# A change to a kernel

A Trainium2 kernel in Tile. Each change is traced through the code before it is run; then its result is given, and at the end why.

## The inputs

From the reference program:

~~~python
D_MODEL = 1024
BATCH = 1
SEQ = 2048
DEPTH = 1
DEC_BATCH = 8
DEC_SEQ = 8
PAST_LEN = 16384
PAGE_SIZE = 128
D_MIX = 2 * D_MODEL
W_POOL = D_MIX // 2
W_LRU = D_MIX - W_POOL
POOL_WINDOWS = (2, 4, 8, 16)
N_POOL_GROUPS = 4
POOL_GROUP = W_POOL // N_POOL_GROUPS
POOL_BUF = 15
LRU_HEADS = 8
LRU_HEAD_DIM = W_LRU // LRU_HEADS
CONV_WIDTH = 4
CONV_BUF = CONV_WIDTH - 1
LRU_C = 8.0
NORM_EPS = 1e-6
D_IN = 2 * W_POOL + 2 * W_LRU
kernel_name = "hymba_pool_rglru_decoder_step"
_drawn_inputs = setup_inputs
def setup_inputs(seed: int = 0) -> dict:
    key = jax.random.key(seed)
    ks = jax.random.split(key, 20)
    f32 = jnp.float32
    a0 = jax.random.uniform(ks[15], (DEPTH, W_LRU), f32, 0.9, 0.999)
    a_base = a0 ** (1.0 / LRU_C)
    return {
        "x_prompt": jax.random.normal(ks[0], (BATCH, SEQ, D_MODEL), f32),
        "x_sample": jax.random.normal(ks[1], (DEC_BATCH, DEC_SEQ, D_MODEL), f32),
        "state_pool": jax.random.normal(ks[2], (DEPTH, DEC_BATCH, POOL_BUF, W_POOL), f32),
        "state_conv": jax.random.normal(ks[3], (DEPTH, DEC_BATCH, CONV_BUF, W_LRU), f32),
        "state_lru": 0.5 * jax.random.normal(ks[4], (DEPTH, DEC_BATCH, W_LRU), f32),
        "norm_pre": 1.0 + 0.1 * jax.random.normal(ks[5], (DEPTH, D_MODEL), f32),
        "norm_post": 1.0 + 0.1 * jax.random.normal(ks[6], (DEPTH, D_MODEL), f32),
        "w_in": jax.random.normal(ks[7], (DEPTH, D_MODEL, D_IN), f32) * D_MODEL ** -0.5,
        "pool_w": jax.random.normal(ks[8], (DEPTH, N_POOL_GROUPS, POOL_GROUP, POOL_GROUP), f32) * POOL_GROUP ** -0.5,
        "pool_scale": 1.0 + 0.1 * jax.random.normal(ks[9], (DEPTH, W_POOL), f32),
        "conv_w": jax.random.normal(ks[10], (DEPTH, CONV_WIDTH, W_LRU), f32) * CONV_WIDTH ** -0.5,
        "conv_b": 0.02 * jax.random.normal(ks[11], (DEPTH, W_LRU), f32),
        "lru_wa": jax.random.normal(ks[12], (DEPTH, LRU_HEADS, LRU_HEAD_DIM, LRU_HEAD_DIM), f32) * LRU_HEAD_DIM ** -0.5,
        "lru_ba": 0.02 * jax.random.normal(ks[13], (DEPTH, W_LRU), f32),
        "lru_wx": jax.random.normal(ks[14], (DEPTH, LRU_HEADS, LRU_HEAD_DIM, LRU_HEAD_DIM), f32) * LRU_HEAD_DIM ** -0.5,
        "lru_bx": 0.02 * jax.random.normal(ks[16], (DEPTH, W_LRU), f32),
        "lru_lam": jnp.log(a_base) - jnp.log1p(-a_base),
        "w_out": jax.random.normal(ks[17], (DEPTH, D_MIX, D_MODEL), f32) * D_MIX ** -0.5,
    }
def setup_inputs(seed=0):
    import zlib
    import numpy as np
    out = dict(_drawn_inputs(seed))
    spreads = {}
    factors = {'lru_ba': 8.0, 'lru_bx': 7.673}
    for name, (base, spread) in spreads.items():
        noise = np.random.default_rng([zlib.crc32(name.encode()), seed]).standard_normal(out[name].shape)
        drawn = base * np.exp(spread * noise) if base else spread * noise
        out[name] = __import__('jax').numpy.asarray(drawn.astype(out[name].dtype))
    for name, factor in factors.items():
        out[name] = (out[name] * factor).astype(out[name].dtype)
    return out
~~~

## The kernel

This version passes the check below. Parts that the changes do not touch are left out, as marked.

~~~python
import math
from contextlib import ExitStack
import numpy as np
import concourse.bass as bass
import concourse.tile as tile
from concourse import mybir
from concourse._compat import with_exitstack
F32 = mybir.dt.float32
F32R = mybir.dt.float32r
I32 = mybir.dt.int32
AF = mybir.ActivationFunctionType
ALU = mybir.AluOpType
P = 128
D = 1024
KT = D // P
T_P = 2048
N_S, S_S = 8, 8
T_ALL = T_P + N_S * S_S
CW = 426
CHUNKS = [(s, min(s + CW, T_ALL)) for s in range(0, T_ALL, CW)]
NCH = len(CHUNKS)
LAST = NCH - 1
XO = 16
XR = [(s - (XO if e == T_ALL else 0), e) for s, e in CHUNKS]
assert all(b - a <= CW for a, b in XR)
PW = T_P - CHUNKS[LAST][0]
PB = 15
CB = 3
# ... lines 29 to 35 stand in the diff
NH = 8
NBLK = 16
EPS = 1e-6
LOG2E = 1.4426950408889634
LN2_HI = 0.693359375
LN2_LO = -2.12194440e-4
ROUND = 12582912.0
PIECE = 512
# ... lines 44 to 51 stand in the diff
MS_AT = 7
@with_exitstack
def hymba_kernel(
# ... lines 55 to 62 left out
    w_out: bass.AP,
# ... lines 64 to 72 left out
):
    nc = tc.nc
    sb = ctx.enter_context(tc.tile_pool(name="sb", bufs=1))
    ps = ctx.enter_context(tc.tile_pool(name="ps", bufs=4, space=bass.MemoryType.PSUM))
    def t_tile(name, dtype=F32):
        return sb.tile([P, TW], dtype, tag="t", bufs=T_BUFS, name=name)
    def e_tile(name):
        return sb.tile([P, EW], F32, tag="e", bufs=E_BUFS, name=name)
    def raw_tile(name):
        return sb.tile([P, 512], F32, tag="raw", bufs=RAW_BUFS, name=name)
    def half_tile(name, dtype=F32R):
        return sb.tile([P, 2, 4 * P], dtype, tag="whl", bufs=8, name=name)
    def z_psum(name):
        return ps.tile([P, 512], F32, tag="z", bufs=4, name=name)
    def s_psum(name):
        return ps.tile([P, 512], F32, tag="s", bufs=4, name=name)
    def split(hi, lo, src, hi_eng, lo_eng):
        if hi_eng is nc.scalar:
            hi_eng.copy(out=hi, in_=src)
        else:
            hi_eng.tensor_copy(out=hi, in_=src)
        lo_eng.tensor_tensor(out=lo, in0=src, in1=hi.bitcast(F32), op=ALU.subtract)
# ... lines 95 to 108 left out
    def softplus4():
        lam = parT[:, C_LAM:C_LAM + NH]
        V = nc.vector
# ... lines 112 to 114 left out
        V.tensor_scalar(out=m, in0=lam, scalar1=-1.0, scalar2=0.0, op0=ALU.mult, op1=ALU.max)
        V.scalar_tensor_tensor(out=z, in0=lam, scalar=-1.0, in1=lam, op0=ALU.mult, op1=ALU.max)
        V.tensor_scalar(out=n, in0=z, scalar1=LOG2E, scalar2=126.0, op0=ALU.mult, op1=ALU.min)
        V.tensor_scalar(out=n, in0=n, scalar1=ROUND, scalar2=-ROUND, op0=ALU.add, op1=ALU.add)
        V.scalar_tensor_tensor(out=r, in0=n, scalar=LN2_HI, in1=z, op0=ALU.mult, op1=ALU.subtract)
        V.scalar_tensor_tensor(out=r, in0=n, scalar=LN2_LO, in1=r, op0=ALU.mult, op1=ALU.add)
        V.tensor_scalar(out=r, in0=r, scalar1=-1.0, scalar2=None, op0=ALU.max)
        V.tensor_scalar(out=q, in0=r, scalar1=1.0 / math.factorial(8), scalar2=None, op0=ALU.mult)
        for i in range(7, 0, -1):
            V.scalar_tensor_tensor(out=q, in0=q, scalar=1.0 / math.factorial(i), in1=r, op0=ALU.add, op1=ALU.mult)
        V.tensor_scalar(out=n, in0=n, scalar1=-1.0, scalar2=127.0, op0=ALU.mult, op1=ALU.add)
        V.tensor_copy(out=n8, in_=n)
        V.tensor_scalar(out=n8, in0=n8, scalar1=23, scalar2=None, op0=ALU.logical_shift_left)
        V.scalar_tensor_tensor(out=e, in0=q, scalar=1.0, in1=n8.bitcast(F32), op0=ALU.add, op1=ALU.mult)
        V.tensor_scalar(out=q, in0=e, scalar1=2.0, scalar2=None, op0=ALU.add)
        V.reciprocal(out=q, in_=q)
        V.tensor_tensor(out=e, in0=e, in1=q, op=ALU.mult)
        V.tensor_tensor(out=r, in0=e, in1=e, op=ALU.mult)
        V.tensor_scalar(out=q, in0=r, scalar1=1.0 / 15, scalar2=None, op0=ALU.mult)
        for i in range(6, 0, -1):
            V.scalar_tensor_tensor(out=q, in0=q, scalar=1.0 / (2 * i + 1), in1=r, op0=ALU.add, op1=ALU.mult)
        V.scalar_tensor_tensor(out=q, in0=q, scalar=1.0, in1=e, op0=ALU.add, op1=ALU.mult)
        V.scalar_tensor_tensor(out=q, in0=q, scalar=2.0, in1=m, op0=ALU.mult, op1=ALU.add)
        V.tensor_scalar(out=lam4, in0=q, scalar1=4.0, scalar2=None, op0=ALU.mult)
    mixed = tc.dram_tile([P, NBLK, T_ALL], F32, name="mixed")
    def load_w(blk):
        t = []
        for h in range(2):
            r = raw_tile(f"wr{blk}_{h}")
            nc.sync.dma_start(out=r, in_=w_in[blk, :, 512 * h:512 * (h + 1)])
            t.append(half_tile(f"w{blk}_{h}"))
            split(t[h][:, 0, :], t[h][:, 1, :], r, nc.scalar, nc.gpsimd)
        return t
    def load_small(src, n, name):
        r = raw_tile(name + "r")
        nc.sync.dma_start(out=r[:, :n], in_=src)
        return split_small(r, n, name)
    def split_small(r, n, name):
# ... lines 153 to 158 stand in the diff
    xraw = [None] * NCH
    def load_x(c, k0, k1):
        lo, hi = XR[c]
        W = hi - lo
        if xraw[c] is None:
            xraw[c] = half_slot(f"xr{c}", F32)
        dst = xraw[c][:, k0 * W:k1 * W].rearrange("p (k t) -> p k t", t=W)
        return nc.sync.dma_start(out=dst, in_=xt[:, k0:k1, lo:hi])
    def x_part(c, k):
        lo, hi = XR[c]
        W = hi - lo
        if xraw[c] is not None:
            return xraw[c][:, k * W:(k + 1) * W]
        t = raw_tile(f"x{c}_{k}")[:, :W]
        nc.sync.dma_start(out=t, in_=xt[:, k, lo:hi])
        return t
    def mean_sq(c, acc):
        ms = s_psum(f"ms{c}")[:, :XR[c][1] - XR[c][0]]
        nc.tensor.matmul(ms, lhsT=ones, rhs=acc, start=True, stop=True)
        return ms
    def rsqrt_table(ms, r, preload=True):
        if preload:
            nc.scalar.preload_act_table_set("natural_log_exp_and_others")
        nc.scalar.activation(out=r, in_=ms, func=AF.Ln, scale=1.0 / D, bias=epsT)
        nc.scalar.activation(out=r, in_=r, func=AF.Exp, scale=-0.5)
    def rsqrt_newton(acc, ms, r):
        V = nc.vector
        V.scalar_tensor_tensor(out=acc, in0=ms, scalar=D * EPS, in1=r, op0=ALU.add, op1=ALU.mult)
        V.scalar_tensor_tensor(out=acc, in0=acc, scalar=-0.5 / D, in1=r, op0=ALU.mult, op1=ALU.mult)
        V.scalar_tensor_tensor(out=r, in0=acc, scalar=1.5, in1=r, op0=ALU.add, op1=ALU.mult)
    def normalise(c, r, lo_engs, squares={}):
        W = XR[c][1] - XR[c][0]
        if xn[c] is None:
            xn[c] = half_slot(f"xh{c}", F32R), half_slot(f"xl{c}", F32R)
        los = []
        def lo():
            if los:
                p, src = los.pop(0)
                lo_part(c, p, src, lo_engs[p.start // W * len(lo_engs) // KT])
        for k in range(KT):
            src = x_part(c, k)
            last = nc.vector.scalar_tensor_tensor(
                out=src, in0=src, scalar=col(C_NP, k), in1=r, op0=ALU.mult, op1=ALU.mult)
            n = 1 if xraw[c] is None or (c == 1 and k < 2) else 2
            if n == 1 or k % 2:
                k0 = k + 1 - n
                if n == 2:
                    src = xraw[c][:, k0 * W:(k + 1) * W]
# ... lines 207 to 215 left out
        eng.tensor_tensor(out=xn[c][1][:, p], in0=src, in1=xn[c][0][:, p].bitcast(F32), op=ALU.subtract)
# ... lines 217 to 221 left out
    def z_k(out, w, c, k, ext=False):
        W = XR[c][1] - XR[c][0]
        o = 0 if ext or c < LAST else XO
        wh, wl = w_k(w, k)
# ... lines 226 to 229 left out
    def z_matmul(w, c, name, ext=False):
        lo, hi = XR[c] if ext else CHUNKS[c]
# ... lines 232 to 237 left out
        for i, (wh, wl, ah, al) in enumerate(terms):
# ... lines 239 to 243 left out
    def hist_tile(name):
        return sb.tile([P, 16], F32, tag="hist", bufs=4, name=name)
    def pool_evac(blk, j, c, Z, hist, rs):
        E = e_tile(f"e{blk}_{c}")
        W = CHUNKS[c][1] - CHUNKS[c][0]
# ... lines 249 to 274 left out
    def pool_window(blk, g, c, E):
        w = WINDOWS[g]
        L = PB + CW if c < LAST else PB + PW + N_S * SP_ST
        src, sh = E, 1
        cur = None
        while sh < w:
            dst = (t_tile if g == 0 and c < LAST else e_tile)(f"s{blk}_{c}_{sh}")
            last = 2 * sh == w
            first = PB if last else 2 * sh - 1
# ... lines 284 to 286 left out
            src, sh = dst, 2 * sh
        S = src
        d = t_tile(f"d{blk}_{c}")
        W = CHUNKS[c][1] - CHUNKS[c][0]
# ... lines 291 to 317 left out
    def pool_mm(g, c, ds, sgs, pw):
        Ys = []
        for j in range(2):
            Y = s_psum(f"y{2 * g + j}_{c}")[:, :CHUNKS[c][1] - CHUNKS[c][0]]
# ... lines 322 to 324 left out
            Ys.append(Y)
        return Ys
    def pool_out(g, c, sgs, Ys):
        lo, hi = CHUNKS[c]
        for j in range(2):
# ... lines 330 to 332 left out
            stores.append(nc.sync.dma_start(out=mixed[:, blk, lo:hi], in_=sgs[j]))
    def load_pw(g):
        return load_small(pool_w[g], 512, f"pw{g}")
    def fold_load(g, q):
        r = raw_tile(f"wt{g}_{q}")
        nc.sync.dma_start(out=r, in_=w_pt[g, q])
        h = sb.tile([P, EW], F32R, tag="e", bufs=E_BUFS, name=f"wth{g}_{q}")[:, :512]
        l = sb.tile([P, 512], F32R, tag="raw", bufs=RAW_BUFS, name=f"wtl{g}_{q}")
        split(h, l, r, nc.scalar, nc.gpsimd)
        return h, l
    def fold_mm(g, q, hr, pw):
        F = s_psum(f"f{g}_{q}")
# ... lines 345 to 347 left out
                (hr[0][:, o[i]:o[i] + P], hr[1][:, o[i]:o[i] + P],
                 pw[:, 0, 256 * i:256 * (i + 1)], pw[:, 1, 256 * i:256 * (i + 1)]) for i in range(2)])
        t = wA[q]
# ... lines 351 to 356 stand in the diff
            nc.sync.dma_start(out=r, in_=w_in[blk, :, 512 * h:512 * (h + 1)])
            split(t[h][:, 0, :], t[h][:, 1, :], r, nc.scalar, nc.gpsimd)
    def pool_direct(g, c, ds, sgs):
        lo, hi = CHUNKS[c]
        for j in range(2):
# ... lines 362 to 364 left out
            stores.append(nc.sync.dma_start(out=mixed[:, blk, lo:hi], in_=sgs[j]))
    def pool_tail(g, c, ds, sgs, pw):
        pool_out(g, c, sgs, pool_mm(g, c, ds, sgs, pw))
    def conv_stage(b, c, U, hist):
        W = CHUNKS[c][1] - CHUNKS[c][0]
        E = e_tile(f"u{b}_{c}")
        n = W if c < LAST else W_LRU_LAST
        if c < LAST:
            nc.scalar.copy(out=E[:, CB:CB + W], in_=U)
        else:
            nc.scalar.copy(out=E[:, CB:CB + PW], in_=U[:, :PW])
            nc.scalar.copy(
# ... lines 377 to 385 left out
        xs = e_tile(f"xs{b}_{c}")[:, :n]
        nc.scalar.activation(
            out=xs, in_=U if c < LAST else E[:, CB:CB + n], func=AF.Identity,
# ... lines 389 to 411 left out
        I = s_psum(f"i{b}_{c}")[:, :n]
# ... lines 413 to 443 left out
    def lru_out(b, c, h, sg):
        lo, hi = CHUNKS[c]
        W = hi - lo
        if c < LAST:
            nc.gpsimd.tensor_tensor(out=sg, in0=sg, in1=h, op=ALU.mult)
        else:
# ... lines 450 to 453 left out
            s3 = sg[:, PW:W].rearrange("p (s t) -> p s t", t=S_S)
            nc.gpsimd.tensor_tensor(out=s3, in0=s3, in1=seq8(h, PW, SC_ST, CB, S_S), op=ALU.mult)
    def lru_store(s):
        b, c = STEPS[s]
        lo, hi = CHUNKS[c]
        nc.sync.dma_start(out=mixed[:, 8 + b, lo:hi], in_=S[s]["sg"])
    V, G, A = nc.vector, nc.gpsimd, nc.scalar
# ... lines 461 to 471 left out
        (eng.copy if eng is A else eng.tensor_copy)(out=wt[b][h][:, 0, :], in_=w_src(b, h))
    def w_lo(b, h, eng):
        eng.tensor_tensor(out=wt[b][h][:, 1, :], in0=w_src(b, h), in1=wt[b][h][:, 0, :].bitcast(F32), op=ALU.subtract)
# ... lines 475 to 477 left out
        V.tensor_scalar(out=xg[k], in0=x_part(0, k), scalar1=col(C_NP, k), scalar2=None, op0=ALU.mult)
    def x_hi(k):
        A.copy(out=xn[0][0][:, k * CW:(k + 1) * CW], in_=xg[k])
    def x_lo(k, eng):
        p = slice(k * CW, (k + 1) * CW)
        eng.tensor_tensor(out=xn[0][1][:, p], in0=xg[k], in1=xn[0][0][:, p].bitcast(F32), op=ALU.subtract)
    sqt = {}
    def square(c, k0, k1):
        A.activation(out=sqt[c][:, k0 * CW:k1 * CW], in_=xraw[c][:, k0 * CW:k1 * CW], func=AF.Square)
    def fold(c, eng, acc, ns):
        W = XR[c][1] - XR[c][0]
# ... lines 489 to 496 left out
    with tc.manual_schedule():
# ... lines 498 to 560 left out
        for eng, o in ((G, 0), (V, half)):
# ... lines 562 to 602 left out
        def sums(c, eng):
            acc = t_tile(f"xa{c}")[:, :XR[c][1] - XR[c][0]]
# ... lines 605 to 619 left out
        SQUARES = {3: (0, 1), 5: (2, 3)}
# ... lines 621 to 626 left out
        LO_ENGS = {2: [V], 3: [V, G, V, G], 4: [V, G]}
        for c in range(1, NCH):
            n = c + 1 if c < LAST else None
            W = CHUNKS[c][1] - CHUNKS[c][0]
# ... lines 631 to 640 left out
            def rsqrt():
                ms = mean_sq(n, accs[n])
# ... lines 643 to 659 left out
            else:
# ... lines 661 to 666 left out
                if c == 2:
                    add_parts()
                    parts = [square_part(k) for k in range(4, KT)]
                    add_parts()
                if n and c not in WIN_LATE:
                    ds.append(pool_window(0, 0, c, E[0]))
                for k in range(KT):
# ... lines 674 to 678 left out
            if n:
                last = normalise(n, r, LO_ENGS[n], SQUARES if c == 1 else {})
            if c == 1:
                silus()
            while len(ds) < 2:
                ds.append(pool_window(len(ds), 0, c, E[len(ds)]))
# ... lines 685 to 689 left out
            Zg.append(gate(1))
# ... lines 691 to 693 left out
            if c == 2:
                normalise(0, r0, [G])
# ... lines 696 to 698 left out
                pool_out(0, c, sgs, Ys)
            pend = (0, c, ds, sgs, pw0)
    for q in range(1, 4):
# ... lines 702 to 710 stand in the diff
                for j in range(2):
                    blk = 2 * g + j
                    Z = z_matmul(wA[2 * j:2 * j + 2] if c == LAST else wA + [j], c, f"v{blk}_{c}", c == LAST)
                    if c == LAST and g + 1 == NG:
                        wv.append(load_w(16 + 8 * j))
                    E, prevE[j] = pool_evac(blk, j, c, Z, prevE[j], None)
                    ds.append(pool_window(blk, g, c, E))
            def gate_blocks():
                for j in range(2):
# ... lines 720 to 723 left out
                    sg = t_tile(f"sg{blk}_{c}")[:, :W]
                    nc.scalar.activation(out=sg, in_=Z, func=AF.Silu)
                    sgs.append(sg)
# ... lines 727 to 744 left out
    late = sb.tile([P, LATE], F32, tag="late", bufs=1, name="late")
# ... lines 746 to 748 left out
    ol = late[:, 472:544].rearrange("p (b t) -> p b t", b=NH)
    with tc.issue_after(stores[-1].ins):
        nc.sync.dma_start(out=stc, in_=st_conv)
# ... lines 752 to 804 stand in the diff
            nc.sync.dma_start(out=r, in_=w_in[blk, :, 512 * h:512 * (h + 1)])
            return r
        def work(r, lo_eng):
            t = half_tile(f"w{blk}_{h}")
            box.setdefault(blk, []).append(t)
            split(t[:, 0, :], t[:, 1, :], r, nc.scalar, lo_eng)
        return load, work
    def gate_w_job(b):
        def load():
            r = raw_tile(f"lw{b}")[:, :256]
            nc.sync.dma_start(out=r, in_=lru_w[b])
            return r
        def work(r, lo_eng):
# ... lines 818 to 829 stand in the diff
        js = [[], [], [], [], []]
        if b == 0:
            js[0].append(gate_w_job(0))
        if b + 1 < NH:
            js[0].append(gate_w_job(b + 1))
            js[1].append(w_job(17 + b, 0, w_box))
            js[2].append(w_job(17 + b, 1, w_box))
# ... lines 837 to 862 stand in the diff
        b, c = STEPS[s]
        t = S[s]
        t["h"], t["nh"] = lru_scan(b, c, *t["rgv"], S[s - 1]["nh"] if c else None)
# ... lines 866 to 868 left out
    def gate_sg(s):
        b, c = STEPS[s]
        W = CHUNKS[c][1] - CHUNKS[c][0]
        sg = t_tile(f"lsg{b}_{c}")[:, :W]
        nc.scalar.activation(out=sg, in_=S[s]["G"], func=AF.Sigmoid)
        S[s]["sg"] = sg
    def gate_sg_mul(s):
        nc.vector.tensor_tensor(out=S[s]["sg"], in0=S[s]["sg"], in1=S[s]["G"], op=ALU.mult)
    def recip(s):
        v = S[s]["rgv"][2]
        nc.vector.reciprocal(out=v, in_=v)
    def gates(s):
        b, c = STEPS[s]
        t = S[s]
        R, I = gate_matmuls(b, c, *t["x"])
        t["rgv"] = lru_gates(b, c, t["xs"], R, I)
    lws = None
    V, G = nc.vector, nc.gpsimd
    def sqrt(s):
        r = S[s]["rgv"][0]
        nc.scalar.activation(out=r, in_=r, func=AF.Sqrt)
    with tc.manual_schedule():
        for s, (b, c) in enumerate(STEPS):
            t = S[s] = {}
            last_b = b == NH - 1
# ... lines 894 to 900 stand in the diff
                lws = sb.tile([P, 2, 512], F32R, tag="sw", bufs=1, name="lws")
            if s % 2 == 0:
                for i in range(max(s - 3, 0), s - 1):
                    sqrt(i)
            if s >= 3:
                tail_scan(s - 3)
# ... lines 907 to 916 stand in the diff
            t["nh_u"], t["xs"] = conv_stage(b, c, U, S[s - 1]["nh_u"] if c else None)
            if s >= 1:
                gates(s - 1)
                recip(s - 1)
            t["x"] = conv_split(b, c, t["xs"])
# ... lines 922 to 1047 stand in the diff
_OUTS = [
    ((T_ALL, D), "float32"),
    ((8, P, N_S + 1, PB), "float32"),
# ... lines 1051 to 1053 left out
def _lay_out(inp):
    f = {k: np.asarray(v) for k, v in inp.items()}
    x = np.concatenate([f["x_prompt"].reshape(T_P, D), f["x_sample"].reshape(N_S * S_S, D)], axis=0)
    xt = x.T.reshape(KT, P, T_ALL).transpose(1, 0, 2)
    w_in = f["w_in"][0].reshape(KT, P, 32, P).transpose(2, 1, 0, 3).reshape(32, P, KT * P)
    w_pt = f["w_in"][0][:, :D].T.reshape(NG, 2, P, 4, 256).transpose(0, 3, 2, 1, 4).reshape(NG, 4, P, 512)
# ... lines 1060 to 1066 left out
    norm_post = np.broadcast_to(f["norm_post"][0], (P, D))
    st_pool = f["state_pool"][0].transpose(2, 0, 1).reshape(8, P, N_S, PB)
    st_conv = f["state_conv"][0].transpose(2, 0, 1).reshape(NH, P, N_S, CB).transpose(1, 0, 2, 3)
    st_lru = f["state_lru"][0].transpose(1, 0).reshape(NH, P, N_S).transpose(1, 0, 2)
    return dict(xt=xt, x=x, w_in=w_in, w_pt=w_pt, pool_w=pool_w, lru_w=lru_w, w_out=f["w_out"][0], par=par,
                norm_post=norm_post, st_pool=st_pool, st_conv=st_conv, st_lru=st_lru)
# ... lines 1073 to 1079 stand in the diff
        arrays[f"in_{name}"] = a
        args.append(nc.dram_tensor(f"in_{name}", a.shape, mybir.dt.from_np(a.dtype), kind="ExternalInput").ap())
    for i, (shape, dtype) in enumerate(_OUTS):
        args.append(nc.dram_tensor(f"out_{i}", shape, mybir.dt.from_np(np.dtype(dtype)), kind="ExternalOutput").ap())
# ... lines 1084 to 1087 left out
    y_p = y[:T_P].reshape(1, T_P, D)
    y_s = y[T_P:].reshape(N_S, S_S, D)
    op = op.transpose(2, 3, 0, 1).reshape(N_S + 1, PB, D)
    oc = oc.reshape(P, NH, N_S + 1, CB).transpose(2, 3, 1, 0).reshape(N_S + 1, CB, D)
    ol = ol.transpose(2, 1, 0).reshape(N_S + 1, D)
# ... lines 1093 to 1095 left out
~~~

## The check

Each version is built for the chip and then run in the instruction-level simulator with its race detector on. The run must end, and the outputs must be finite and agree with the reference within bounds. A version can fail by a data race, a semaphore race, a deadlock, NaN or inf, wrong values, a read of memory that it has not written, or a refusal by the build. The simulator fills memory that was never written with NaN and refuses most reads of bytes that still belong to an earlier tile. Tile gives a tile its slot at its first write; tiles of one tag take their slots in the order in which the code first writes them, while other ready work may be reordered; a deadlock over slots is found when the kernel is built. The race detector takes semaphore waits and drains, with what follows from them, as order. Queue order serves between TensorE's matmuls and transposes, except in the row-tile case below; on another engine it does not order a compute instruction's write after an earlier compute instruction's read, whatever the distance. It also counts as data races, when nothing orders them, two engines on one PSUM bank and 32-partition quadrant, reads included; two matmuls from different row tiles of one tiling mode into one bank and quadrant; and two Pool instructions in which different Q7 cores both read or both write the same 16 partitions, the cores being counted from each operand's start partition. A wait on an engine's compute instruction covers its earlier compute instructions. Most reads of SBUF or PSUM bytes last written under another tensor's name are refused, padding included.

## Change 1, to the kernel above

~~~diff
--- before.py
+++ after.py
@@ -29,7 +29,7 @@
 SP_ST = PB + S_S
 SC_ST = CB + S_S
 W_LRU_LAST = PW + N_S * SC_ST
-TW = max(PB + CW, W_LRU_LAST)
+TW = max(PB + CW, W_LRU_LAST, 512)
 EW = max(PB + CW, PB + PW + N_S * SP_ST, 512)
 NG = 4
 WINDOWS = (2, 4, 8, 16)
@@ -44,8 +44,9 @@
 C_SCALE, C_CW, C_CB, C_BA, C_BX, C_LAM, C_NP = 0, 8, 40, 48, 56, 64, 72
 N_PAR = 80
 WIN_LATE = (3,)
-N_STAGE = 4
-STAGE_FROM = 17
+T3, T1, T2, T4 = range(4)
+PER_SLOT = KT * CW // (2 * PIECE)
+N_PAIR = T_P // (2 * P)
 LATE = 544
 MS0_AT = 9
 MS1_AT = 5
@@ -153,6 +154,10 @@
         t = sb.tile([P, 2, 512], F32R, tag="sw", bufs=1, name=name)
         split(t[:, 0, :n], t[:, 1, :n], r[:, :n], nc.scalar, nc.gpsimd)
         return t
+    wtd = tc.dram_tile([P, 4, KT, PIECE], F32, name="wtd")
+    s2d = tc.dram_tile([P, N_PAIR, 2, PIECE], F32, name="s2d")
+    def tp_tile(name):
+        return sb.tile([P, 512], F32, tag="tp", bufs=4, name=name)
     def half_slot(name, dtype):
         return sb.tile([P, KT * CW], dtype, tag="xn", bufs=2 * NCH, name=name)
     xn = [None] * NCH
@@ -351,6 +356,24 @@
         split(t[:, 0, :], t[:, 1, :], F, nc.scalar, nc.vector)
     def fold_q(g, q, pw):
         fold_mm(g, q, fold_load(g, q), pw)
+    def w_combos():
+        for k in range(KT):
+            r = {}
+            for i, j in ((0, 0), (1, 1), (0, 1), (1, 0)):
+                r[i, j] = tp_tile(f"wo{k}_{i}{j}")
+                nc.sync.dma_start(
+                    out=r[i, j], in_=w_out[(8 * i + k) * P:(8 * i + k + 1) * P, PIECE * j:PIECE * (j + 1)])
+            def sub(j, o, a, b):
+                nc.vector.tensor_tensor(out=o, in0=a, in1=b, op=ALU.subtract)
+                nc.sync.dma_start(out=wtd[:, j, k, :], in_=o)
+            yield
+            sub(T1, r[0, 0], r[0, 1], r[0, 0])
+            yield
+            sub(T3, r[0, 1], r[1, 1], r[0, 1])
+            yield
+            sub(T2, r[1, 1], r[1, 1], r[0, 0])
+            yield
+            sub(T4, r[1, 0], r[1, 0], r[1, 1])
     def load_in(t, blk):
         for h in range(2):
             r = raw_tile(f"wr{blk}_{h}")
@@ -702,9 +725,12 @@
         fold_q(1, q, pw)
     for j in range(2):
         load_in(wB[2 * j:2 * j + 2], 10 + j)
+    combos = w_combos()
     for g in range(1, NG):
         prevE = [None, None]
         for c in range(NCH):
+            for _ in range(3):
+                next(combos, None)
             W = CHUNKS[c][1] - CHUNKS[c][0]
             ds, sgs = [], []
             def values():
@@ -752,53 +778,8 @@
         nc.sync.dma_start(out=stl, in_=st_lru)
     with tc.issue_after(last.ins):
         softplus4()
-    staged = [0]
-    def stage_tile(name):
-        staged[0] += 1
-        if staged[0] > STAGE_FROM and staged[0] % 3 == 0:
-            return half_tile(name, F32)[:, 0, :]
-        return raw_tile(name)
-    pieces = {}
-    per_slot = (KT * CW) // PIECE
-    todo = [(k, h) for k in range(NBLK) for h in range(2)]
-    main, rest = todo[:per_slot * NCH], todo[per_slot * NCH:]
-    rest = [(k, h, q) for (k, h) in rest for q in range(2)]
-    assert len(rest) <= NCH
-    wo = [None] * NCH
-    def piece_job(s, i, k, h, q=None):
-        n = PIECE if q is None else PIECE // 2
-        off = 0 if q is None else q * n
-        def load():
-            r = stage_tile(f"wo{k}_{h}_{off}")[:, :n]
-            nc.sync.dma_start(out=r, in_=w_out[k * P:(k + 1) * P, h * PIECE + off:h * PIECE + off + n])
-            return r
-        def work(r, lo_eng):
-            if wo[s] is None:
-                wo[s] = half_slot(f"wh{s}", F32R), half_slot(f"wl{s}", F32R)
-            ap = [w[:, i * PIECE:i * PIECE + n] for w in wo[s]]
-            split(ap[0], ap[1], r, nc.scalar, lo_eng)
-            pieces.setdefault((k, h), []).append((off, n, ap))
-        return load, work
     TILES = [(s, min(s + P, T_ALL)) for s in range(0, T_ALL, P)]
-    SHORT, SHORT_AT, TAIL = len(TILES) - 1, 8, 256
-    mt = {}
-    def mixed_job(i, q, e):
-        lo, hi = TILES[i]
-        n = hi - lo
-        def load():
-            r = raw_tile(f"mr{i}_{q}_{e}").rearrange("p (b t) -> p b t", t=P)[:, :, :n]
-            b0 = 8 * q + 4 * e
-            nc.sync.dma_start(out=r, in_=mixed[:, b0:b0 + 4, lo:hi])
-            return r
-        def work(r, lo_eng):
-            t = mt[i, 2 * q + e] = half_tile(f"m{i}_{2 * q + e}")
-            hi3 = t[:, 0, :].rearrange("p (b t) -> p b t", t=P)
-            if n < P:
-                lo3 = hi3[:, :, n:2 * n]
-            else:
-                lo3 = t[:, 1, :].rearrange("p (b t) -> p b t", t=P)
-            split(hi3[:, :, :n], lo3, r, nc.scalar, lo_eng)
-        return load, work
+    SHORT = len(TILES) - 1
     def w_job(blk, h, box):
         def load():
             r = raw_tile(f"wr{blk}_{h}")
@@ -818,12 +799,6 @@
             o = 256 * (b % 2)
             split(lws[:, 0, o:o + 256], lws[:, 1, o:o + 256], r, nc.scalar, lo_eng)
         return load, work
-    slot_jobs = []
-    for s in range(NCH):
-        js = [piece_job(s, i, k, h) for i, (k, h) in enumerate(main[s * per_slot:(s + 1) * per_slot])]
-        if s < len(rest):
-            js.append(piece_job(s, per_slot, *rest[s]))
-        slot_jobs.append(js)
     w_box = {16: wu, 24: wgl}
     jobs = {}
     for b in range(NH):
@@ -837,26 +812,292 @@
             js[4] += [w_job(25 + b, h, w_box) for h in range(2)]
         for c in range(NCH):
             jobs[b, c] = js[c]
-    out_jobs = [j for js in slot_jobs for j in js]
-    first_mixed = [mixed_job(0, q, e) for q in range(2) for e in range(2)]
-    queue = out_jobs[0:15] + first_mixed[0:2] + out_jobs[15:19] + first_mixed[2:4] + out_jobs[19:]
-    queue += [mixed_job(1, q, e) for q in range(2) for e in range(2)]
-    inflight = []
-    def issue():
-        while queue and len(inflight) < N_STAGE + (2 if staged[0] >= STAGE_FROM else 0):
-            j = queue.pop(0)
-            inflight.append((j[1], j[0]()))
-    def work(engs):
-        for eng in engs:
-            if inflight:
-                f, r = inflight.pop(0)
-                f(r, eng)
     def run_jobs(js, engs):
         rs = [j[0]() for j in js]
         for i, (j, r) in enumerate(zip(js, rs)):
             j[1](r, engs[i % len(engs)])
-    def load_mixed(i):
-        run_jobs([mixed_job(i, q, e) for q in range(2) for e in range(2)], (nc.vector,))
+    wslots, acc_t = {}, []
+    def region(r, k, i):
+        p = r * KT + k
+        if p // PER_SLOT not in wslots:
+            wslots[p // PER_SLOT] = half_slot(f"ws{p // PER_SLOT}", F32R)
+        o = (p % PER_SLOT * 2 + i) * PIECE
+        return wslots[p // PER_SLOT][:, o:o + PIECE]
+    W_SRC = {"b11": (0, 0), "b21": (1, 0), "b22": (1, 1)}
+    n_wld = [0]
+    def w_load(j, k):
+        n_wld[0] += 1
+        r = stage(f"w{j}_{k}", n_wld[0] % 2)
+        if j in W_SRC:
+            i, h = W_SRC[j]
+            src = w_out[(8 * i + k) * P:(8 * i + k + 1) * P, PIECE * h:PIECE * (h + 1)]
+        else:
+            src = wtd[:, j, k, :]
+        nc.sync.dma_start(out=r, in_=src)
+        return r
+    def w_split(r, k, src, lo_eng=None):
+        split(region(r, k, 0), region(r, k, 1), src, nc.scalar, lo_eng or nc.vector)
+    def load_region(r, j, k0, k1, lo_eng=None):
+        for k in range(k0, k1):
+            w_split(r, k, w_load(j, k), lo_eng)
+    def acc(i):
+        while len(acc_t) <= i:
+            j = len(acc_t)
+            if j < 2 * ACC_SLOT:
+                if j % ACC_SLOT == 0:
+                    acc_slot[0] = half_slot(f"ac{j}", F32)
+                o = j % ACC_SLOT * PIECE
+                acc_t.append(acc_slot[0][:, o:o + PIECE])
+            else:
+                acc_t.append(t_tile(f"ac{j}")[:, :PIECE])
+        return acc_t[i]
+    ACC_SLOT = KT * CW // PIECE
+    acc_slot = [None]
+    def stage(name, e):
+        return (raw_tile, tp_tile)[e](name)
+    def load_a(i, q, e):
+        lo, hi = TILES[i]
+        r = stage(f"a{i}_{q}_{e}", e)
+        b0 = 8 * q + 4 * e
+        nc.sync.dma_start(out=r.rearrange("p (b t) -> p b t", t=P), in_=mixed[:, b0:b0 + 4, lo:hi])
+        return r
+    def split_a(name, src, lo_eng=None):
+        t = half_tile(name)
+        split(t[:, 0, :], t[:, 1, :], src, nc.scalar, lo_eng or nc.vector)
+        return t
+    def tt(out, a, b, op=ALU.subtract, eng=None):
+        (eng or nc.vector).tensor_tensor(out=out, in0=a, in1=b, op=op)
+    def product(bank, a, r, start, stop, c0=0, c1=PIECE):
+        for k in range(KT):
+            ah, al = (a[k // 4][:, i, (k % 4) * P:(k % 4 + 1) * P] for i in range(2))
+            wh, wl = (region(r, k, i)[:, c0:c1] for i in range(2))
+            out = bank[:, c0:c1]
+            nc.tensor.matmul(out, lhsT=ah, rhs=wh, start=start and k == 0, stop=False)
+            nc.tensor.matmul(out, lhsT=ah, rhs=wl, start=False, stop=False)
+            nc.tensor.matmul(out, lhsT=al, rhs=wh, start=False, stop=stop and k == KT - 1)
+    def product_short(bank, a, r):
+        for k in range(KT):
+            ah = a[:, k // 4, (k % 4) * P:(k % 4 + 1) * P]
+            for i in range(2):
+                nc.tensor.matmul(bank, lhsT=ah, rhs=region(r, k, i), start=(k == 0 and i == 0),
+                                 stop=(k == KT - 1 and i == 1))
+    A = {}
+    raws = {}
+    bank = {}
+    n_bank = [0]
+    def new_bank(name):
+        n_bank[0] += 1
+        return (z_psum, s_psum)[n_bank[0] % 2](name)
+    def load_11(g):
+        raws[g] = [load_a(2 * g, 0, e) for e in range(2)]
+    def prep_11(g, lo_eng=None):
+        A["p1", g] = [split_a(f"a11_{g}_{e}", raws[g][e], lo_eng) for e in range(2)]
+    def load_21(g):
+        raws["b", g] = [load_a(2 * g + 1, 0, e) for e in range(2)]
+    def prep_s3(g, lo_eng=None):
+        A["p7", g] = []
+        for e in range(2):
+            tt(raws["b", g][e], raws[g][e], raws["b", g][e])
+            A["p7", g].append(split_a(f"s3_{g}_{e}", raws["b", g][e], lo_eng))
+    def p1(g):
+        bank["a", g] = new_bank(f"p1_{g}")
+        product(bank["a", g], A["p1", g], 0, True, True)
+        nc.scalar.copy(out=acc(g), in_=bank["a", g])
+    def p7(g):
+        b = new_bank(f"p7_{g}")
+        product(b, A["p7", g], 1, True, True)
+        tt(acc(N_PAIR + g), b, acc(g), ALU.add)
+    def short_a(q):
+        lo, hi = TILES[SHORT]
+        n = hi - lo
+        t = half_tile(f"as{q}")
+        for e in range(2):
+            r = stage(f"as{q}_{e}", e).rearrange("p (b t) -> p b t", t=P)[:, :, :n]
+            b0 = 8 * q + 4 * e
+            nc.sync.dma_start(out=r, in_=mixed[:, b0:b0 + 4, lo:hi])
+            h3 = t[:, e, :].rearrange("p (b t) -> p b t", t=P)
+            split(h3[:, :, :n], h3[:, :, n:2 * n], r, nc.scalar, nc.vector)
+        return t
+    rr = {}
+    def load_2(g):
+        for q, i, key in ((0, 2 * g, "x"), (0, 2 * g + 1, "y"), (1, 2 * g + 1, "z")):
+            rr[key, g] = [load_a(i, q, e) for e in range(2)]
+    def prep_s2(g):
+        A["p6", g] = []
+        for e in range(2):
+            x1, y1, z1 = (rr[key, g][e] for key in "xyz")
+            tt(y1, y1, z1, ALU.add)
+            tt(x1, y1, x1)
+            A["p6", g].append(split_a(f"s2_{g}_{e}", x1))
+            nc.sync.dma_start(out=s2d[:, g, e, :], in_=x1)
+    def prep_22(g):
+        A["p4", g] = [split_a(f"a22_{g}_{e}", rr["z", g][e]) for e in range(2)]
+    def prep_s1(g):
+        A["p5", g] = [split_a(f"s1_{g}_{e}", rr["y", g][e]) for e in range(2)]
+    def p6(g):
+        b = new_bank(f"p6_{g}")
+        product(b, A["p6", g], 2, True, True)
+        tt(acc(2 * N_PAIR + g % 2), b, acc(g), ALU.add)
+        tt(acc(N_PAIR + g), b, acc(N_PAIR + g), ALU.add)
+    def p4(g):
+        b = bank["c", g] = new_bank(f"p4_{g}")
+        product(b, A["p4", g], 1, True, True)
+        tt(acc(2 * N_PAIR + 2 + g % 2), b, acc(N_PAIR + g), ALU.add)
+    def stats(i, n=P):
+        return sb.tile([P, 8], F32, tag="st", bufs=3, name=f"st{i}")[:n]
+    def load_res(i):
+        lo, hi = TILES[i]
+        xs = []
+        for h in range(2):
+            xr = e_tile(f"xr{i}_{h}")[:hi - lo, :PIECE]
+            nc.sync.dma_start(out=xr, in_=x[lo:hi, h * PIECE:(h + 1) * PIECE])
+            xs.append(xr)
+        return xs
+    def square(o, junk, st, g):
+        nc.scalar.activation(out=junk, in_=o, func=AF.Square, accum_out=st[:, g:g + 1])
+    def rsqrt_cols(st, n_sq):
+        V = nc.vector
+        ms, r, u = st[:, 5:6], st[:, 6:7], st[:, 7:8]
+        V.tensor_scalar(out=ms, in0=st[:, 0:1], scalar1=1.0 / D, scalar2=EPS, op0=ALU.mult, op1=ALU.add)
+        for g in range(1, n_sq):
+            V.scalar_tensor_tensor(out=ms, in0=st[:, g:g + 1], scalar=1.0 / D, in1=ms, op0=ALU.mult, op1=ALU.add)
+        nc.scalar.activation(out=r, in_=ms, func=AF.Sqrt)
+        V.tensor_scalar(out=u, in0=ms, scalar1=-0.5, scalar2=None, op0=ALU.mult)
+        V.reciprocal(out=r, in_=r)
+        V.tensor_scalar(out=u, in0=u, scalar1=r, scalar2=r, op0=ALU.mult, op1=ALU.mult)
+        V.tensor_scalar(out=r, in0=u, scalar1=1.5, scalar2=r, op0=ALU.add, op1=ALU.mult)
+        return r
+    def finish(i, os, r, xs):
+        lo, hi = TILES[i]
+        n = hi - lo
+        for h in range(2):
+            nc.vector.scalar_tensor_tensor(
+                out=os[h], in0=os[h], scalar=r, in1=gp[:n, h * PIECE:(h + 1) * PIECE], op0=ALU.mult, op1=ALU.mult)
+            tt(xs[h], os[h], xs[h], ALU.add, nc.gpsimd)
+            nc.sync.dma_start(out=y[lo:hi, h * PIECE:(h + 1) * PIECE], in_=xs[h])
+    def p5(g):
+        b = new_bank(f"p5_{g}")
+        product(b, A["p5", g], 0, True, True)
+        i = 2 * g + 1
+        xs = load_res(i)
+        st = stats(i)
+        u2, c21, c22 = (acc(2 * N_PAIR + j) for j in (g % 2, 2 + g % 2, 4))
+        u3 = acc(N_PAIR + g)
+        square(c21, bank["c", g], st, 0)
+        tt(c22, b, u3, ALU.add)
+        tt(u3, b, u2, ALU.add)
+        square(c22, b, st, 1)
+        finish(i, [c21, c22], rsqrt_cols(st, 2), xs)
+    def load_4(g):
+        rr["w", g] = [load_a(2 * g, 1, e) for e in range(2)]
+        rr["s", g] = []
+        for e in range(2):
+            r = stage(f"s2r{g}_{e}", e)
+            nc.sync.dma_start(out=r, in_=s2d[:, g, e, :])
+            rr["s", g].append(r)
+    def prep_12(g):
+        A["p2", g] = [split_a(f"a12_{g}_{e}", rr["w", g][e]) for e in range(2)]
+    def prep_s4(g):
+        A["p3", g] = []
+        for e in range(2):
+            s2 = rr["s", g][e]
+            tt(s2, rr["w", g][e], s2)
+            A["p3", g].append(split_a(f"s4_{g}_{e}", s2))
+    R21, R22 = 2, 1
+    def p2(g):
+        b = bank["d", g] = new_bank(f"p2_{g}")
+        product(b, A["p2", g], R21, True, True)
+        tt(acc(g), b, acc(g), ALU.add)
+    def p3(g):
+        b = bank["e", g] = new_bank(f"p3_{g}")
+        product(b, A["p3", g], R22, True, True)
+        i = 2 * g
+        xs = load_res(i)
+        st = stats(i)
+        c11, c12 = acc(g), acc(N_PAIR + g)
+        square(c11, bank["d", g], st, 0)
+        tt(c12, b, c12, ALU.add)
+        square(c12, b, st, 1)
+        finish(i, [c11, c12], rsqrt_cols(st, 2), xs)
+    def p3_last(g):
+        V = nc.vector
+        i = 2 * g
+        lo, hi = TILES[i]
+        H = PIECE // 2
+        xs = load_res(i)
+        st = stats(i)
+        bs = [new_bank(f"p3_{g}_{h}") for h in range(2)]
+        c11, c12 = acc(g), acc(N_PAIR + g)
+        square(c11, bank["d", g], st, 0)
+        ys = [raw_tile(f"y{i}_{h}") for h in range(2)]
+        def gain(h, a, o):
+            tt(ys[h][:, a], o, gp[:, h * PIECE + a.start:h * PIECE + a.stop], ALU.mult)
+        gain(0, slice(0, PIECE), c11)
+        halves = [slice(h * H, (h + 1) * H) for h in range(2)]
+        for h, a in enumerate(halves):
+            product(bs[h], A["p3", g], R22, True, True, a.start, a.stop)
+        for h, a in enumerate(halves):
+            tt(c12[:, a], bs[h][:, a], c12[:, a], ALU.add)
+            square(c12[:, a], bs[h][:, a], st, 1 + h)
+            if h == 0:
+                gain(1, a, c12[:, a])
+        ms = rsqrt_cols
+        r = rsqrt_cols(st, 3)
+        gain(1, halves[1], c12[:, halves[1]])
+        for h in range(2):
+            V.scalar_tensor_tensor(out=ys[h], in0=ys[h], scalar=r, in1=xs[h], op0=ALU.mult, op1=ALU.add)
+            nc.sync.dma_start(out=y[lo:hi, h * PIECE:(h + 1) * PIECE], in_=ys[h])
+    S_ = {}
+    def short_1():
+        S_["fg"] = sb.tile([P, 2, 512], F32, name="fg")
+        b = new_bank("s1")
+        product_short(b, S_["a1"], 0)
+        nc.scalar.copy(out=S_["fg"][:, 0, :], in_=b)
+    def short_2():
+        b = new_bank("s2")
+        product_short(b, S_["a1"], 0)
+        f, g = (S_["fg"][:, i, :] for i in range(2))
+        tt(g, b, f, ALU.add)
+    def short_3(h):
+        b = new_bank(f"s3{h}")
+        product_short(b, S_["a2"], (R21, R22)[h])
+        f = S_["fg"][:, h, :]
+        tt(f, b, f, ALU.add)
+    def short_out():
+        lo, hi = TILES[SHORT]
+        n = hi - lo
+        xs = load_res(SHORT)
+        st = stats(SHORT, n)
+        os = []
+        for h in range(2):
+            f = S_["fg"][:, h, :]
+            dn = stage(f"dn{h}", h)
+            nc.sync.dma_start(out=dn[:n, :], in_=f[n:2 * n, :])
+            tt(f[:n, :], f[:n, :], dn[:n, :], ALU.add)
+            square(f[:n, :], dn[:n, :], st, h)
+            os.append(f[:n, :])
+        finish(SHORT, os, rsqrt_cols(st, 2), xs)
+    early_w = {1: [(0, "b11", k) for k in range(6)],
+               2: [(0, "b11", 6), (0, "b11", 7)] + [(1, T3, k) for k in range(4)],
+               3: [(1, T3, k) for k in range(4, 8)]}
+    held = []
+    def early(c, part):
+        if part == 0:
+            held[:] = [(r, k, w_load(j, k)) for r, j, k in early_w.get(c, ())]
+            if c == 3:
+                load_11(0)
+            elif c == 4:
+                load_11(1)
+                load_21(0)
+        elif part == 1:
+            for i, (r, k, src) in enumerate(held[:3]):
+                w_split(r, k, src, (V, G, V)[i])
+            del held[:3]
+        elif part == 2:
+            for i, (r, k, src) in enumerate(held):
+                w_split(r, k, src, (G, G, V)[i])
+            if c == 4:
+                prep_11(0)
     STEPS = [(b, c) for b in range(NH) for c in range(NCH)]
     S = {}
     def tail_scan(s):
@@ -894,7 +1135,7 @@
             js = jobs[b, c]
             jr = [j[0]() for j in js]
             if last_b:
-                issue()
+                early(c, 0)
             U = z_matmul(w_box[16 + b], c, f"u{b}_{c}")
             if s == 0:
                 pool_tail(*pend)
@@ -907,10 +1148,8 @@
             if s >= 1:
                 gate_sg(s - 1)
                 gate_sg_mul(s - 1)
-            if last_b and c:
-                work((V, V, V))
             if last_b:
-                issue()
+                early(c, 1)
             if s >= 3:
                 tail_out(s - 3)
                 lru_store(s - 3)
@@ -922,126 +1161,104 @@
             t["G"] = z_matmul(w_box[24 + b], c, f"lg{b}_{c}")
             for j, r in zip(js, jr):
                 j[1](r, V)
-            if last_b and c:
-                work((G, G, V))
+            if last_b:
+                early(c, 2)
         n = len(STEPS)
         assert n % 2 == 0
-        issue()
         sqrt(n - 3)
         sqrt(n - 2)
+        p1(0)
+        prep_11(1)
         tail_scan(n - 3)
         gate_sg(n - 1)
         gate_sg_mul(n - 1)
-        work((V, V))
-        issue()
         tail_out(n - 3)
         lru_store(n - 3)
         gates(n - 1)
-        while inflight:
-            work((V, G, V))
-            issue()
+        prep_s3(0)
+        p1(1)
+        load_11(2)
         recip(n - 1)
         tail_scan(n - 2)
         tail_out(n - 2)
         sqrt(n - 1)
+        prep_11(2)
+        load_21(1)
+        p7(0)
         tail_scan(n - 1)
         tail_out(n - 1)
         lru_store(n - 2)
         lru_store(n - 1)
+        prep_s3(1)
     gp = sb.tile([P, D], F32, tag="sw", bufs=1, name="gp")
     nc.sync.dma_start(out=gp, in_=norm_post)
     nc.sync.dma_start(out=o_conv, in_=oc)
     nc.sync.dma_start(out=o_lru, in_=ol)
-    def out_matmuls(m, o, k, c0, c1, n):
-        mh, ml = (m[k // 4][:, i, (k % 4) * P:(k % 4 + 1) * P] for i in range(2))
-        h = c0 // PIECE
-        for (off, w, ap) in pieces[(k, h)]:
-            lo, hi = max(c0, h * PIECE + off), min(c1, h * PIECE + off + w)
-            if lo >= hi:
-                continue
-            out = o[:, lo - h * PIECE:hi - h * PIECE]
-            wh, wl = (t[:, lo - h * PIECE - off:hi - h * PIECE - off] for t in ap)
-            first, last = k == 0 and lo == c0, k == NBLK - 1 and hi == c1
-            nc.tensor.matmul(out, lhsT=mh, rhs=wh, start=first, stop=False)
-            nc.tensor.matmul(out, lhsT=mh, rhs=wl, start=False, stop=last and n < P)
-            if n == P:
-                nc.tensor.matmul(out, lhsT=ml, rhs=wh, start=False, stop=last)
-    def out_tile(i, final):
-        V = nc.vector
-        m = [mt[i, e] for e in range(4)]
-        lo, hi = TILES[i]
-        n = hi - lo
-        xs = []
-        for h in range(2):
-            xr = e_tile(f"xr{i}_{h}")[:n, :PIECE]
-            nc.sync.dma_start(out=xr, in_=x[lo:hi, h * PIECE:(h + 1) * PIECE])
-            xs.append(xr)
-        O = [z_psum(f"o{i}_0"), s_psum(f"o{i}_1")]
-        groups = [(0, PIECE, O[0]), (PIECE, D, O[1])]
-        if final:
-            groups = [(0, PIECE, O[0]), (PIECE, D - TAIL, O[1]), (D - TAIL, D, z_psum(f"o{i}_2"))]
-            for c0, c1, o in groups:
-                for k in range(NBLK):
-                    out_matmuls(m, o, k, c0, c1, n)
+    S_["a1"] = short_a(0)
+    load_region(2, T2, 0, 4)
+    for g in range(2, N_PAIR):
+        p1(g)
+        if g == 2:
+            short_1()
+        if g + 1 < N_PAIR:
+            load_11(g + 1)
+            prep_11(g + 1)
+            load_21(g)
+            prep_s3(g)
         else:
-            for k in range(NBLK):
-                for c0, c1, o in groups:
-                    out_matmuls(m, o, k, c0, c1, n)
-        if n < P:
-            for h, (c0, c1, o) in enumerate(groups):
-                up = raw_tile(f"up{i}_{h}")
-                nc.scalar.copy(out=up[n:2 * n, :], in_=o[n:2 * n, :])
-                dn = raw_tile(f"dn{i}_{h}")
-                nc.sync.dma_start(out=dn[:n, :], in_=up[n:2 * n, :])
-                V.tensor_tensor(out=dn[:n, :], in0=o[:n, :], in1=dn[:n, :], op=ALU.add)
-                groups[h] = c0, c1, dn
-        st = sb.tile([P, 8], F32, tag="st", bufs=3, name=f"st{i}")[:n]
-        ms, r, u = st[:, 3:4], st[:, 4:5], st[:, 5:6]
-        ts = [raw_tile(f"y{i}_{h}")[:n, :] for h in range(2)] if final else None
-        def part(c0, c1):
-            return slice(c0 % PIECE, c0 % PIECE + c1 - c0)
-        def square(g):
-            c0, c1, o = groups[g]
-            junk = e_tile(f"j{i}_{g}")
-            nc.scalar.activation(out=junk[:n, :c1 - c0], in_=o[:n, part(c0, c1)], func=AF.Square,
-                                 accum_out=st[:, g:g + 1])
-        def times_gain(g):
-            c0, c1, o = groups[g]
-            V.tensor_tensor(out=ts[c0 // PIECE][:, part(c0, c1)], in0=o[:n, part(c0, c1)], in1=gp[:n, c0:c1], op=ALU.mult)
-        for g in range(len(groups) - 1):
-            square(g)
-            if final:
-                times_gain(g)
-        if final:
-            V.tensor_tensor(out=ms, in0=st[:, 0:1], in1=st[:, 1:2], op=ALU.add)
-            V.tensor_scalar(out=ms, in0=ms, scalar1=1.0 / D, scalar2=EPS, op0=ALU.mult, op1=ALU.add)
+            load_21(g)
+            prep_s3(g)
+            load_2(0)
+            prep_s2(0)
+        if g == 3:
+            load_region(2, T2, 4, 8)
+        elif g == N_PAIR - 1:
+            load_region(0, T1, 0, 8)
+        p7(g - 1)
+    p7(N_PAIR - 1)
+    load_region(1, T4, 0, 8)
+    order, preps = [], []
+    for g in range(0, N_PAIR, 2):
+        if g in (0, N_PAIR - 2):
+            order += [("p6", g), ("p6", g + 1), ("p4", g), ("p5", g), ("p4", g + 1), ("p5", g + 1)]
+            preps += [("p6", g), ("p4", g), ("p6", g + 1), ("p5", g), ("p4", g + 1), ("p5", g + 1)]
         else:
-            V.tensor_scalar(out=ms, in0=st[:, 0:1], scalar1=1.0 / D, scalar2=EPS, op0=ALU.mult, op1=ALU.add)
-        g = len(groups) - 1
-        square(g)
-        V.scalar_tensor_tensor(out=ms, in0=st[:, g:g + 1], scalar=1.0 / D, in1=ms, op0=ALU.mult, op1=ALU.add)
-        nc.scalar.activation(out=r, in_=ms, func=AF.Sqrt)
-        V.tensor_scalar(out=u, in0=ms, scalar1=-0.5, scalar2=None, op0=ALU.mult)
-        if final:
-            times_gain(g)
-        V.reciprocal(out=r, in_=r)
-        V.tensor_scalar(out=u, in0=u, scalar1=r, scalar2=r, op0=ALU.mult, op1=ALU.mult)
-        V.tensor_scalar(out=r, in0=u, scalar1=1.5, scalar2=r, op0=ALU.add, op1=ALU.mult)
-        for h in range(2):
-            t = ts[h] if final else e_tile(f"y{i}_{h}")[:n, :PIECE]
-            if final:
-                V.scalar_tensor_tensor(out=t, in0=t, scalar=r, in1=xs[h], op0=ALU.mult, op1=ALU.add)
-            else:
-                c0, c1, o = groups[h]
-                V.scalar_tensor_tensor(out=t, in0=o[:n, :], scalar=r, in1=gp[:n, c0:c1], op0=ALU.mult, op1=ALU.mult)
-                V.tensor_tensor(out=t, in0=t, in1=xs[h], op=ALU.add)
-            nc.sync.dma_start(out=y[lo:hi, h * PIECE:(h + 1) * PIECE], in_=t)
-    order = [i for i in range(len(TILES)) if i != SHORT]
-    order.insert(SHORT_AT, SHORT)
-    for n, i in enumerate(order):
-        if 0 < n < len(order) - 1:
-            load_mixed(order[n + 1])
-        out_tile(i, n == len(order) - 1)
+            for h in (g, g + 1):
+                order += [("p6", h), ("p4", h), ("p5", h)]
+                preps += [("p6", h), ("p4", h), ("p5", h)]
+    tail = [("p2", 0), ("p2", 1), ("p3", 0)]
+    for g in range(2, N_PAIR):
+        tail += [("p2", g), ("p3", g - 1)]
+    tail.append(("p3", N_PAIR - 1))
+    order += tail
+    preps += tail
+    prep = {"p6": prep_s2, "p4": prep_22, "p5": prep_s1, "p2": prep_12, "p3": prep_s4}
+    mms = {"p6": p6, "p4": p4, "p5": p5, "p2": p2, "p3": p3}
+    n_prep = 1
+    for i, (n, g) in enumerate(order):
+        while n_prep < len(preps) and n_prep - i < 4:
+            kind, pg = preps[n_prep]
+            if kind == "p6":
+                load_2(pg)
+            elif kind == "p2":
+                load_4(pg)
+            prep[kind](pg)
+            n_prep += 1
+        if (n, g) == ("p3", N_PAIR - 1):
+            p3_last(g)
+        else:
+            mms[n](g)
+        if (n, g) == ("p6", 0):
+            short_2()
+            S_["a2"] = short_a(1)
+        elif (n, g) == ("p6", N_PAIR - 1):
+            load_region(2, "b21", 0, 8)
+        elif (n, g) == ("p4", N_PAIR - 1):
+            load_region(1, "b22", 0, 8)
+        elif (n, g) == ("p3", 0):
+            short_3(0)
+            short_3(1)
+            short_out()
 T_BUFS = 9
 RAW_BUFS = 4
 E_BUFS = 4
@@ -1073,7 +1290,8 @@
 def kernel(**inputs):
     import concourse.bacc as _bacc
     from concourse.bass_utils import run_bass_kernel_spmd as _run
-    nc = _bacc.Bacc("TRN2", target_bir_lowering=False, num_devices=1)
+    nc = _bacc.Bacc("TRN2", target_bir_lowering=False, num_devices=1,
+                      dynamic_dma_scratch_size=1024)
     arrays, args = {}, []
     for name, a in _lay_out(inputs).items():
         a = np.ascontiguousarray(a)
~~~

### Trace

1. Hunks in order.
- `TW` gains a floor of 512 (tag t).
- Constants `T3, T1, T2, T4`, `PER_SLOT` and `N_PAIR` replace the staging constants.
- DRAM tiles `wtd` and `s2d` are added, and tag tp with 4 bufs.
- `w_combos` is added: DVE subtractions stored to `wtd`.
- The generator is stepped three times per pool chunk.
- `piece_job`, `mixed_job`, `queue` and `work` go.
- Weight regions, accumulators, seven products, the short tile and `early` come in.
- The last LRU block calls `early`, and its tail runs `p1` and `p7` for the first pairs.
- A new output loop replaces `out_tile`.
- `dynamic_dma_scratch_size=1024` is passed to the builder.

2. Does it fit in SBUF? `T_ALL` is 2112, so the chunks start at 0, 426, 852, 1278, 1704 and `PW` is 344. Old `TW` was max(441, 432) = 441.
Growth: tag t is 9*(2048-1764) = 2556 B, tp is 4*2048 = 8192 B and `fg` is 4096 B, together 14844 B. Scratch falls from 16384 to 1024, which frees 15360 B. The earlier version fitted, so this one fits with at least 516 B more room, whatever the unseen tiles take; padding tag t to 32 B only lowers the growth. Every visible DMA is issued on `nc.sync`, and the Trainium skill places the descriptor ring under Pool-issued DMAs only.

3. Is the algebra right? `w_combos` forms T1 = B12-B11, T3 = B22-B12, T2 = B22-T1 and T4 = B21-T2, with the sign turned. `r[0,0]` holds T1 when T2 reads it, and `r[1,1]` holds T2 when T4 reads it.
On the A side: S3 = A11-A21; `tt(y1, y1, z1, ALU.add)` gives S1; `tt(x1, y1, x1)` gives S2; `tt(s2, w, s2)` gives S4 = A12-S2.
Sums: `p7` puts P1+P7 in acc(8+g). `p6` puts P1+P6 (U2) in acc(16+g%2) and U3 in acc(8+g). `p4` adds P4, correct for the turned T4, giving C21. `p5` writes C22 = P5+U3, then U4 = P5+U2 into acc(8+g). `p2` gives C11 and `p3` gives C12 = P3+U4. These agree with A·B.

4. Does the generator finish? It has 8*4 = 32 yields and gets 3*5*3 = 45 `next` calls. T4 of k = 7 comes at call 33, during g = 3, before the LRU phase first loads from `wtd`. Each k takes four tp tiles, and the next four are asked for only after the T4 store is written in code, so tp has no cycle.

5. Which weights does each region hold when used? `PER_SLOT` is 3408//1024 = 3, so 24 (region, k) pairs need 8 slots.
- Region 0: b11 for `p1` and `short_1`. T1 is loaded at g = 7 after the last `p1`, then serves `short_2` and `p5`.
- Region 1: T3, then T4 after `p7(7)`, then b22 after `p4(7)`.
- Region 2: T2, then b21 after `p6(7)`.
`p2` uses 2 and `p3` uses 1, matching `R21, R22`. Slot 5 mixes k = 7 of region 1 with k = 0, 1 of region 2, on disjoint columns.

6. xn slots: ten, all held by the activations. c = 1 takes ws0 and ws1, with xn[0] finished. c = 2 takes ws2 and ws3 after xn[1]. c = 3 takes ws4 and ws5 after xn[2]. `p1(0)` takes ac0 and `p7(0)`, through acc(8), takes ac6, after xn[3]. ws6 and ws7 take xn[4]'s pair. Exactly ten, each in time for the manual order.

7. Tag t: acc 12 to 20 are nine tiles against `T_BUFS = 9`, and nothing later asks for tag t. acc(20) is written in `p5(0)` before acc(19) in `p4(1)`; both only need slots of finished LRU tiles.

8. Manual tail, staging: at c = 1 six loads alternate tp and raw, 3 and 3. At c = 3 there are 2+2, plus `load_11(0)` 1+1. At c = 4 three pairs are held, 3 and 3. whl: eight slots, four for the last block's weights, a11_0 in two others, and a11_1 and s3_0 after the weights' last matmul, already issued. PSUM: p1_0 and p7_0 go in tag s beside R and I, four in all. The waits point backwards.

9. Output loop, whl: `as0` lives until `short_2`. Preps ahead of `p6(0)`: s2_0, a22_0, s2_1, s1_0, which with `as0` is nine tiles for eight slots. Can s1_0's second half be satisfied? It waits for an s2_0 tile, released by `p6(0)`'s matmuls, which need only s2_0, T2 and a bank. No return edge. `as1` then lives until `short_3`; a22_1's second half waits for `p6(1)`, whose operand s2_1 is already placed. No cycle.

10. Output loop, staging: before `p4(7)` the lookahead has prepared p2 0 and p2 1, so w0, s0, w1 and s1 hold all four raw and all four tp. `load_region(1, "b22", 0, 8)` follows in code and needs a stage tile. w0 and s0 are released by `prep_s4(0)`, later in code. Does `prep_s4(0)` need b22? It needs whl slots. With a12_0, a12_1, s1_7 and `as1` it may wait for `p5(7)`, which reads region 0 (T1), a bank and acc(20). Nothing there reads b22. This section is outside `manual_schedule`, so ready work may pass the blocked load. After `prep_s4(0)` two raw and two tp circulate and the eight loads pass.

11. The same question for `dn` in `short_out`: w2, s2, w3, s3 fill raw and tp. `prep_s4(2)` needs two whl slots; a12_2, s4_1 and a12_3 occupy six, and `as1` is freed by `short_3`. Satisfiable; `dn` then gets its tile. e has four bufs and neither prep asks for e, so that closes as well.

12. Operand rules. Each `tt` on a bank has one PSUM input and an SBUF output. `square` reads SBUF and writes fp32 junk to a PSUM bank whose DVE reads come earlier, a dependency Tile tracks per bank. Pool touches only SBUF, from partition 0. Each bank has one accumulation group, and `p3_last` uses two banks for its halves, reading only the columns written. The stats columns read (0 to 2) are written by `square` first.

13. Short tile: hi columns 0-63 and lo columns 64-127 of each 128-column block of `as0` are written in both e passes, each in its own t[:, e, :]; k//4 picks e. `dn[:n]` is DMAed from `f[n:2*n]`, then added. f = A1·B11 and g = A1·T1 + f = A1·B12, then A2 terms are added. Correct.

14. Names: `A = {}` replaces the ScalarE alias. Its visible users (`x_hi`, the first `square`, the `w_hi` form) run earlier; later visible code spells `nc.scalar`. Lines left out cannot be judged.

15. Weighing: no certain fault appears. The riskiest place is the b22 load with every stage tile held, closed by `prep_s4` depending on neither b22 nor new stage tiles. What remains is builder scheduling over slots and a little extra rounding from the recombination. The forecast is a pass, with deadlock next.

Verdict before the run: it passes the check (chance of passing: 77 in 100).

### Result

The version passed the check. It also gave the right result on a Trainium2 chip.

## Why change 1 passed

A near version deadlocked:

~~~text
DeadlockException: Deadlock detected!
Tile ac21_8854 (needed by I-8856, InstTensorTensor from kernel.py::869) is waiting for a slot of tag 't' of pool 'sb' (bufs=9); all of that tag's slots are held by ac12_8298, ac13_8373, ac14_8494, ac15_8521, ac16_8616, ac17_8677, ac18_8711, ac19_8767, ac20_8768.
Tile xr9_0_9258 (needed by I-9259, InstDMACopy from kernel.py::953) is waiting for a slot of tag 'e' of pool 'sb' (bufs=4); all of that tag's slots are held by xr3_0_8849, xr3_1_8851, xr7_0_9122, xr7_1_9124.
[cut]
~~~

From that version to this one:

~~~diff
--- before.py
+++ after.py
@@ -982,5 +982,5 @@
         xs = load_res(i)
         st = stats(i)
-        u2, c21, c22 = (acc(2 * N_PAIR + j + g % 2) for j in (0, 2, 4))
+        u2, c21, c22 = (acc(2 * N_PAIR + j) for j in (g % 2, 2 + g % 2, 4))
         u3 = acc(N_PAIR + g)
         square(c21, bank["c", g], st, 0)
~~~

`acc` hands tiles out once and never renews them. `ACC_SLOT` is 3408//512 = 6, so accumulators 0 to 11 lie in two xn slots and the rest take tag t, where `T_BUFS = 9` leaves room for 12 to 20 only. The line `u2, c21, c22 = (acc(2 * N_PAIR + j) for j in (g % 2, 2 + g % 2, 4))` keeps to this: 16 and 17 for U2, 18 and 19 for C21, and 20 alone for C22, rewritten by every `p5`.

The near version added `g % 2` to the last offset too. `p5(1)` then asks for accumulator 21, a tenth tile. The message shows ac21 waiting while ac12 to ac20 hold all nine slots. The waiting InstTensorTensor is likely `tt(c22, b, u3, ALU.add)` of `p5(1)`. Those nine serve later pairs as well, so their releases lie behind further work. The second complaint fits: xr3 belongs to `p5(1)` and xr7 to `p5(3)`, both odd and both needing ac21. They hold the four e slots, so xr9 of `p5(4)` cannot load. The exact closing path is likely, as the message is cut. That one slot number separates the versions comes from the code and the message.

The trace in hindsight. Step 7 decided it: "acc 12 to 20 are nine tiles against `T_BUFS = 9`", with no later request for tag t. The near run confirms that nine is the exact limit.

Recounted and found right: 516 B in step 2, 33 calls in step 4, eight weight slots in step 5, ten xn slots in step 6, nine whl tiles for eight in step 9, and four raw plus four tp in steps 10 and 11. One sentence of step 12 is too broad: it says that `square` writes its junk to a PSUM bank, but in `short_out` the call `square(f[:n, :], dn[:n, :], st, h)` writes it to `dn`, an SBUF staging tile, after `tt` has read that tile. This does not change the verdict.

The pass settles the slot doubts of steps 8 to 11 and the fit of step 2. Step 2 leaned on unseen DMA issuers, and step 14 said that left-out lines could not be judged. Step 10's reordering past the blocked b22 loads was an argument from dependencies; the build bears it out. Step 15 named b22 as riskiest, while the tag t count had no spare slot.

To carry over. When long-lived accumulators are cached by index in a shared tag, list every index the expressions can yield, parity terms included, and compare the count with the tag's bufs; a cached tile keeps its slot until its last use in any later trip.
